# A change to a kernel

A Trainium2 kernel in Tile. Each change is traced through the code before it is run; then its result is given, and at the end why.

## The inputs

From the reference program:

~~~python
D_MODEL = 1024
BATCH = 1
SEQ = 1024
DEPTH = 2
CHUNK = 64
Q_BLOCK = 128
A_WIDTH = D_MODEL // 2
CONV_WIDTH = 31
B_WIDTH = D_MODEL // 2
LRU_BLOCKS = 8
LRU_BLOCK_DIM = B_WIDTH // LRU_BLOCKS
LRU_CONV_WIDTH = 4
LRU_C = 8.0
IN_WIDTH = 2 * A_WIDTH + 2 * B_WIDTH
DIFF_HEADS = D_MODEL // 128
DIFF_HEAD_DIM = 64
DIFF_V_DIM = 2 * DIFF_HEAD_DIM
QK_WIDTH = DIFF_HEADS * 2 * DIFF_HEAD_DIM
V_WIDTH = DIFF_HEADS * DIFF_V_DIM
ROPE_THETA = 10000.0
D_FF = ((8 * D_MODEL // 3 + 255) // 256) * 256
LN_EPS = 1e-5
DN_ALPHA = (2 * DEPTH) ** 0.25
DN_BETA = (8 * DEPTH) ** -0.25
N_EVEN = (DEPTH + 1) // 2
N_ODD = DEPTH // 2
NEG_INF = -1e30
kernel_name = 'hybrid_conv_lru_diffattn_streaming_encoder'
~~~

The reference program's inputs, by name, type and shape:

~~~text
x: float32 [1, 1024, 1024]
even_w_in: float32 [1, 1024, 2048]
even_b_in: float32 [1, 2048]
even_conv_w: float32 [1, 31, 512]
even_conv_b: float32 [1, 512]
even_cnorm_g: float32 [1, 512]
even_cnorm_b: float32 [1, 512]
even_lru_conv_w: float32 [1, 4, 512]
even_lru_conv_b: float32 [1, 512]
even_w_a: float32 [1, 8, 64, 64]
even_b_a: float32 [1, 512]
even_w_x: float32 [1, 8, 64, 64]
even_b_x: float32 [1, 512]
even_lru_lambda: float32 [1, 512]
even_w_out: float32 [1, 1024, 1024]
odd_w_qkv: float32 [1, 1024, 3072]
odd_lambda_q1: float32 [1, 64]
odd_lambda_k1: float32 [1, 64]
odd_lambda_q2: float32 [1, 64]
odd_lambda_k2: float32 [1, 64]
odd_subln_g: float32 [1, 128]
odd_w_out: float32 [1, 1024, 1024]
mix_ln_g: float32 [2, 1024]
mix_ln_b: float32 [2, 1024]
ffn_w_gate: float32 [2, 1024, 2816]
ffn_w_up: float32 [2, 1024, 2816]
ffn_w_down: float32 [2, 2816, 1024]
ffn_ln_g: float32 [2, 1024]
ffn_ln_b: float32 [2, 1024]
~~~

## The kernel

This version passes the check below. Parts that the changes do not touch are left out, as marked.

~~~python
import math
from collections import deque
import numpy as np
import concourse.bass as bass
import concourse.tile as tile
from concourse import mybir
F32 = mybir.dt.float32
F32R = mybir.dt.float32r
AF = mybir.ActivationFunctionType
ALU = mybir.AluOpType
AX = mybir.AxisListType
PSUM = bass.MemoryType.PSUM
DRAM = bass.MemoryType.DRAM
P = 128
S = 1024
D = 1024
KT = 8
HALF = 512
NPAGE = 35
MM = 215.7
PG = 1024
HALO = 32
NSMALL = 856
D_FF = 2816
NFF = D_FF // P
NCH = NFF // 2
EPS = 1e-5
ALPHA = 4 ** 0.25
LINIT = 0.8 - 0.6 * math.exp(-0.3)
NH = 8
class _Fake:
    def __getattr__(self, n):
        return self
    def __call__(self, *a, **k):
        return self
    def __getitem__(self, k):
        return self
    def __enter__(self):
        return self
    def __exit__(self, *a):
        return False
FAKE = _Fake()
class Page:
    def __init__(self, tile, r, kind, idx):
        self.tile, self.r, self.kind, self.idx = tile, r, kind, idx
class Bank:
    def __init__(self, i, ap):
        self.i, self.ap = i, ap
class Unit:
    def __init__(self, raw):
        self.raw, self.lo, self.hi = raw, None, None
SETS = {"Exp": ("exp",), "Tanh": ("exp", "sigmoid", "gelu", "silu"), "Sigmoid": ("sigmoid",), "Sqrt": ("sqrt",),
        "Gelu_apprx_tanh": ("gelu",), "Silu": ("silu",)}
class Order:
    ENGINES = ("pe", "act", "dve", "pool", "sp")
    def __init__(self, tc):
        self.tc = tc
        self.ops = []
        self.cells = {}
        self.users = {}
        self.tag_now = {}
        self.memo = {}
        self.before = {}
    def region(self, ap):
        key = (ap.offset, ap.ap, ap.name if ap.name.startswith(("SM", "PS")) else len(ap.tensor.shape) > 2)
        if ap.name.startswith("xt"):
            key += (1,)
        got = self.memo.get(key)
        if got is None:
            pat = ap.ap
            if ap.tensor.space == DRAM:
                g, pat, off, quads = 512, ap.ap, ap.offset, (0,)
            else:
# ... lines 74 to 80 left out
            starts = [off]
            run = 1
            for i, (st, n) in enumerate(pat):
                if i == len(pat) - 1 and st == 1:
                    run = n
                elif st:
                    starts = [s + st * j for s in starts for j in range(n)]
            cols = set()
            for s in starts:
                cols.update(range(s // g, (s + run - 1) // g + 1))
            if g == 512 and ap.tensor.space != DRAM:
                cols = range(min(cols), max(cols) + 1)
            got = self.memo[key] = tuple(c * 4 + q for c in cols for q in quads)
        return got
    def touch(self, i, deps, ap, write):
        name = ap.name
        if name.startswith(("in_", "out_")) or not hasattr(ap.tensor, "tag"):
            return
        tile = self.cells.get(name)
        if tile is None:
            tile = self.cells[name] = {}
            tag = ap.tensor.tag
            old = self.tag_now.get(tag)
            self.tag_now[tag] = name
            self.users[name] = set()
            if old:
                self.before[name] = old
        self.users[name].add(i)
        psum = name.startswith("PS")
        for c in self.region(ap):
            e = tile.get(c)
            if e is None:
                e = tile[c] = [None, []]
                for u in self.users.get(self.before.get(name), ()):
                    deps.setdefault(u, 0)
            if e[0] is not None and e[0] != i:
                if write:
                    deps.setdefault(e[0], 0)
                else:
                    deps[e[0]] = 1
            if write or psum:
                for r in e[1]:
                    if r != i:
                        deps.setdefault(r, 0)
                e[0], e[1] = i, []
            else:
                e[1].append(i)
    def note(self, eng, name, ins, a, k):
        i = len(self.ops)
        deps = {}
        aps = [x for x in (*a, *k.values()) if hasattr(x, "ap") and hasattr(x, "tensor")]
        out = a[0] if a else k["out"]
        outs = [out] + [k[x] for x in ("accum_out",) if x in k]
        reads = [x for x in aps if not any(x is o for o in outs)]
        for x in reads:
            self.touch(i, deps, x, False)
        for x in outs:
            self.touch(i, deps, x, True)
# ... lines 139 to 190 left out
    def lag(self, p, o, raw):
        if p.dma:
            return 1070 if o.eng == "pe" else 910
        if p.eng == o.eng:
            return (127 if p.eng == "dve" else 100 if p.eng in ("act", "pool") else 0) if raw else 0
        return {"pe": 197, "act": 140, "dve": 130, "pool": 75, "sp": 0}[p.eng] + (self.margin if o.eng == "pe" else 0)
    def solve(self):
# ... lines 198 to 219 left out
        free = dict.fromkeys(self.ENGINES, 0.0)
        ready = {e: [] for e in self.ENGINES}
        order = {e: [] for e in self.ENGINES}
# ... lines 223 to 231 left out
        while done < n:
# ... lines 233 to 274 left out
            for j, raw in succ[i]:
                est[j] = max(est[j], end + self.lag(o, ops[j], raw))
                left[j] -= 1
                if not left[j]:
                    ready[ops[j].eng].append(j)
                    dirty.add(ops[j].eng)
            done += 1
        self.total = max(free.values())
        return order
    margin = 70
    patience = 1500
    switch = 3000
    def apply(self):
        info = mybir.DependencyInfo(mybir.DependencyClass.NoSync, mybir.DependencyReason.DATA)
        for seq in self.solve().values():
            for a, b in zip(seq, seq[1:]):
                self.tc.add_manual_dep(self.ops[b].ins, self.ops[a].ins.name, info, reason="order")
        for name, old in self.before.items():
            a = self.ops[min(self.users[old], key=lambda i: self.start[i])]
            for i in self.users[name]:
                if not any(d in self.users[name] for d in self.ops[i].deps):
                    self.tc.add_manual_dep(self.ops[i].ins, a.ins.name, info, reason="page")
class Op:
    __slots__ = ("i", "ins", "eng", "deps", "cost", "table", "dma", "label")
    def __init__(self, i, ins, eng, deps):
        self.i, self.ins, self.eng, self.deps = i, ins, eng, deps
class Engine:
    def __init__(self, order, name, e):
        self.order, self.name, self.e = order, name, e
    def __getattr__(self, op):
        f = getattr(self.e, op)
        def call(*a, **k):
            r = f(*a, **k)
            self.order.note(self.name, op, r.ins, a, k)
            return r
        return call
class Core:
    def __init__(self, order, nc):
        for attr, name in (("tensor", "pe"), ("scalar", "act"), ("vector", "dve"), ("gpsimd", "pool"), ("sync", "sp")):
            setattr(self, attr, Engine(order, name, getattr(nc, attr)))
class Trunk:
    def __init__(self, tc, io, order=None, lead0=4, lead1=4, ratio1=1.75, ratio2=0.6, pool_a=9, pool_b=14):
        self.dry = order is None
        self.tc = FAKE if self.dry else tc
        self.rec = None if self.dry else Order(tc)
        self.nc = FAKE if self.dry else Core(self.rec, tc.nc)
        self.io = FAKE if self.dry else io
        self.lead0, self.lead1 = lead0, lead1
        self.ratio1, self.ratio2 = ratio1, ratio2
        self.pool_a, self.pool_b = pool_a, pool_b
        self.order = [] if self.dry else order
        self.next_use = 0
        self.next_load = 0
        self.loaded = {}
        self.live = 0
        self.cap = 4
        self.reserve = 0
        self.unsplit = 0
        self.ahead = 1
    def setup(self, sb, ps, dr):
        if self.dry:
            sb = ps = dr = FAKE
        self.sb = sb
        self.count = 0
        self.PS = ps.tile([P, 8, 512], F32, name="PS")
        self.qk_d = dr.tile([NH, 2, 2, P, S], F32, name="qk_d")
        self.v_d = dr.tile([2, S, D], F32, name="v_d")
        self.r_d = dr.tile([HALF, D], F32, name="r_d")
        self.SM = sb.tile([P, NSMALL], F32, name="SM")
        self.nsmall = 0
        self.rings = {}
        self.ident = self.small(P)
        self.nc.sync.dma_start(self.ident, self.io["eye"])
        self.free = deque(range(NPAGE))
        self.ring_h = {False: deque(), True: deque()}
        self.carved = {False: {}, True: {}}
        self.want = {False: 2, True: 3}
        self.xt = [sb.tile([P, KT * S], F32R, name=f"xt{i}") for i in range(2)]
        self.XTH, self.XTL = [x.rearrange("p (k t) -> p k t", k=KT) for x in self.xt]
        self.ring_x = deque()
        self.banks = deque(range(8))
    def small(self, n):
        self.nsmall += n
        assert self.nsmall <= NSMALL
        return self.SM[:, self.nsmall - n:self.nsmall]
    def ring(self, name, n, bufs):
        if name not in self.rings:
            self.rings[name] = [[self.small(n) for _ in range(bufs)], 0]
        r = self.rings[name]
        r[1] += 1
        return r[0][r[1] % bufs]
    def alloc(self, r=False, width=PG):
        assert self.free, "no page left"
        i = self.free.popleft()
        self.count += 1
        t = self.sb.tile([P, width], F32R if r else F32, tag=f"g{i}", name=f"g{i}_{self.count}")
        return Page(t, r, "g", i)
    def halloc(self, r=False):
        ring, carved = self.ring_h[r], self.carved[r]
        if not ring or (len(carved) < self.want[r] and len(self.free) > self.reserve):
            g = self.alloc(r)
            carved[g.idx] = [Page(g.tile[:, i * HALF:(i + 1) * HALF], r, "h", g.idx) for i in range(2)]
            ring.extend(carved[g.idx])
        return ring.popleft()
    def xalloc(self):
        return self.ring_x.popleft() if self.ring_x else self.halloc(True)
    def lend(self):
        for i in range(16):
            t = self.xt[i // 8][:, (i % 8) * S + HALF:(i % 8 + 1) * S]
            self.ring_x.append(Page(t, True, "x", i))
    def release(self, *pages):
        for p in pages:
            if p.kind == "g":
                self.free.append(p.idx)
            elif p.kind == "x":
                self.ring_x.append(p)
            else:
                ring, carved = self.ring_h[p.r], self.carved[p.r]
                ring.append(p)
                if len(carved) > self.want[p.r] and all(x in ring for x in carved[p.idx]):
                    for x in carved.pop(p.idx):
                        ring.remove(x)
                    self.free.append(p.idx)
    def pg(self, page):
        return page.tile.bitcast(F32) if page.r else page.tile
    def pr(self, page):
        assert page.r
        return page.tile
    def bank(self):
        i = self.banks.popleft()
        return Bank(i, self.PS[:, i, :])
    def unbank(self, *banks):
        for b in banks:
            self.banks.append(b.i)
    def unit_src(self, key):
        io = self.io
        kind = key[0]
        if kind == "win":
            return io["even_w_in"][0][:, key[1] * P:(key[1] + 1) * P], "col"
        if kind == "wout0":
            return io["even_w_out"][0][key[1] * P:(key[1] + 1) * P, :], "row"
        if kind == "gate":
            return io["ffn_w_gate"][key[1]][:, key[2] * P:(key[2] + 1) * P], "col"
        if kind == "up":
            return io["ffn_w_up"][key[1]][:, key[2] * P:(key[2] + 1) * P], "col"
        if kind == "down":
            return io["ffn_w_down"][key[1]][key[2] * P:(key[2] + 1) * P, :], "row"
        if kind == "qk":
            m, h = key[1], key[2]
            return io["odd_w_qkv"][0][:, m * D + h * P:m * D + (h + 1) * P], "col"
# ... lines 425 to 430 left out
    def load(self, key):
        nc = self.nc
        src, form = self.unit_src(key)
        u = Unit(self.alloc())
        raw = self.pg(u.raw)
        if form == "col":
            nc.sync.dma_start(raw.rearrange("p (k c) -> p k c", k=KT), src.rearrange("(k p) c -> p k c", p=P))
        elif form == "two":
            nc.sync.dma_start(raw.rearrange("p (k c) -> p k c", k=2), src.rearrange("(k p) c -> p k c", p=P))
        else:
            nc.sync.dma_start(raw, src)
        return u
    def ready(self, u):
        if u.hi is None:
            u.hi, u.lo = self.alloc(True), self.alloc(True)
            self.split(self.pr(u.hi), self.pr(u.lo), self.pg(u.raw))
            self.release(u.raw)
            self.unsplit -= 1
    def split(self, hi, lo, src):
        self.nc.scalar.copy(hi, src)
        self.nc.vector.tensor_tensor(lo, src, hi.bitcast(F32), ALU.subtract)
    def prefetch(self, n=9999):
        if self.dry:
            return
        while (self.next_load < min(n, len(self.order)) and self.live < self.cap
               and len(self.free) >= 3 + 2 * self.unsplit + self.reserve):
            self.fetch()
    def fetch(self):
        self.loaded[self.next_load] = self.load(self.order[self.next_load])
        self.next_load += 1
        self.live += 1
        self.unsplit += 1
    def get(self, *key):
        if self.dry:
            self.order.append(key)
            return FAKE
        i = self.next_use
        assert self.order[i] == key, (self.order[i], key)
        if i not in self.loaded:
            assert i == self.next_load
            self.fetch()
        self.next_use += 1
        u = self.loaded.pop(i)
        self.ready(u)
        self.prefetch()
        for n in range(i + 1, i + 1 + self.ahead):
            if n in self.loaded:
                self.ready(self.loaded[n])
        return u
    def drop(self, *units):
        if self.dry:
            return
        for u in units:
            self.release(u.lo, u.hi)
            self.live -= 1
        self.prefetch()
    def three(self, out, ah, al, bh, bl, start, stop):
        mm = self.nc.tensor.matmul
        mm(out, ah, bh, start=start, stop=False)
        mm(out, ah, bl, start=False, stop=False)
        mm(out, al, bh, start=False, stop=stop)
    def colmul(self, bank, u, h):
        self.run(self.colmul_g(bank, u, h))
    def colmul_g(self, bank, u, h):
        wh = self.pr(u.hi).rearrange("p (k c) -> p k c", k=KT)
        wl = self.pr(u.lo).rearrange("p (k c) -> p k c", k=KT)
        ts = slice(h * HALF, (h + 1) * HALF)
        for k in range(KT):
            self.three(bank.ap, wh[:, k, :], wl[:, k, :], self.XTH[:, k, ts], self.XTL[:, k, ts], k == 0, k == KT - 1)
            if k % 2:
                yield 6 * MM
    def run(self, g):
        for _ in g:
            pass
    def bcast(self, vec):
        p = self.alloc()
        self.nc.sync.dma_start(self.pg(p), vec.partition_broadcast(P))
        return p
    def layer_norm(self, r, g, b):
        nc = self.nc
        st = self.ring("st", 12, 4)
        mv = self.ring("mv", 4, 4)
        for i in range(2):
            nc.vector.bn_stats(st[:, 6 * i:6 * i + 6], r[:, i * 512:(i + 1) * 512])
        nc.vector.bn_aggr(mv[:, 0:2], st)
        nc.gpsimd.tensor_scalar(mv[:, 2:3], mv[:, 1:2], EPS, 1.0, ALU.add, ALU.mult)
        nc.gpsimd.tensor_tensor(mv[:, 3:4], mv[:, 2:3], self.mhalf, ALU.pow)
        nc.vector.scalar_tensor_tensor(r, r, mv[:, 0:1], self.pg(g), ALU.subtract, ALU.mult)
        nc.vector.scalar_tensor_tensor(r, r, mv[:, 3:4], self.pg(b), ALU.mult, ALU.add)
    def transpose_in(self, src, t):
        nc = self.nc
        for j in range(2):
            bk = self.bank()
            for i in range(4):
                k = 4 * j + i
                nc.tensor.transpose(bk.ap[:, i * P:(i + 1) * P], src[:, k * P:(k + 1) * P], self.ident)
            b3 = bk.ap.rearrange("p (k t) -> p k t", k=4)
            hi = self.XTH[:, 4 * j:4 * j + 4, t * P:(t + 1) * P]
            lo = self.XTL[:, 4 * j:4 * j + 4, t * P:(t + 1) * P]
            self.split(hi, lo, b3)
            self.unbank(bk)
    def constants(self):
        nc, io = self.nc, self.io
# ... lines 534 to 544 left out
        s1, s2 = self.pg(pa)[:, :P], self.pg(pb)[:, :P]
# ... lines 546 to 570 left out
    def vec(self, name, i=0):
        c = self.col[name] + i if not self.dry else 0
        return self.v1[:, c:c + 1]
    def mixer_constants(self):
        nc, io = self.nc, self.io
# ... lines 576 to 602 left out
        hi, lo = self.alloc(True), self.alloc(True)
# ... lines 604 to 606 left out
    def load_x(self, t, page):
        self.nc.sync.dma_start(self.pg(page), self.io["x"][0][t * P:(t + 1) * P, :])
    def glu(self, i, h, bv, bg):
        nc = self.nc
        s = self.halloc()
        nc.scalar.activation(self.pg(s), bg.ap, AF.Sigmoid, bias=self.vec("even_b_in", 4 + i))
        g = self.pg(self.Y[h][i])[:, HALO * h:HALO * h + HALF]
        nc.vector.scalar_tensor_tensor(g, bv.ap, self.vec("even_b_in", i), self.pg(s), ALU.add, ALU.mult)
        self.unbank(bv, bg)
        if h == 0:
            nc.vector.tensor_copy(self.pg(self.Y[1][i])[:, 0:HALO], g[:, HALF - HALO:HALF])
        self.release(s)
    def cv(self, h, i):
        w = HALF + HALO * h
        return self.pg(self.Y[h][i])[:, w:w + HALF]
    def xb(self, h, i):
        return self.pg(self.X[h][i])[:, 0:HALF]
    def ge(self, h, i):
        return self.pg(self.X[h][i])[:, HALF:]
# ... lines 626 to 630 left out
        def wcol(s):
            c = (30 - s) * 4 + i
            return self.v2[:, c:c + 1]
        def span(s):
            a = 0 if h else s
            return slice(a, HALF), g[:, off + a - s:off + HALF - s]
        pages = [self.cring[n % len(self.cring)] for n in range(self.cnext, self.cnext + 4)]
# ... lines 638 to 662 left out
    def conv_mean(self, h):
        nc = self.nc
        v = [self.cv(h, i) for i in range(4)]
        bm = self.bank()
        for i in range(4):
            nc.tensor.matmul(bm.ap, self.ones, v[i], start=i == 0, stop=i == 3)
        for i in range(4):
            nc.vector.tensor_sub(v[i], v[i], bm.ap)
        self.unbank(bm)
    def conv_var(self, h):
        nc = self.nc
        v = [self.cv(h, i) for i in range(4)]
        sq = [self.halloc() for _ in range(2)]
        self.bvar = self.bank()
        for i in range(4):
            q = self.pg(sq[i % 2])
            nc.scalar.activation(q, v[i], AF.Square)
            nc.tensor.matmul(self.bvar.ap, self.ones, q, start=i == 0, stop=i == 3)
        self.release(*sq)
    def conv_scale(self, h):
        nc = self.nc
        v = [self.cv(h, i) for i in range(4)]
        sd, rs = self.halloc(), self.halloc()
        nc.scalar.activation(self.pg(sd), self.bvar.ap, AF.Sqrt, bias=self.epsc)
        self.unbank(self.bvar)
        nc.vector.reciprocal(self.pg(rs), self.pg(sd))
        for i in range(4):
            nc.vector.tensor_mul(v[i], v[i], self.pg(rs))
            nc.scalar.activation(v[i], v[i], AF.Silu, bias=self.vec("even_cnorm_b", i), scale=self.vec("even_cnorm_g", i))
        self.release(sd, rs)
    def conv_out(self, h):
        ts = slice(h * HALF, (h + 1) * HALF)
        for i in range(4):
            self.split(self.XTH[:, i, ts], self.XTL[:, i, ts], self.cv(h, i))
# ... lines 697 to 699 left out
        hi, lo = self.bd
# ... lines 701 to 818 left out
        self.reserve = 0
# ... lines 820 to 843 left out
    def gate_in(self, i, h):
        u = self.get("win", 8 + i)
        bk = self.bank()
        self.colmul(bk, u, h)
        self.drop(u)
        self.nc.scalar.activation(self.ge(h, i), bk.ap, AF.Identity, bias=self.vec("even_b_in", 8 + i))
        self.unbank(bk)
    def conv_half_b(self):
        self.release(*self.cring)
        self.conv_mean(1)
        self.conv_var(1)
        self.conv_scale(1)
        self.conv_out(1)
        self.release(*self.Y[1])
    def rowmul(self, h, units, ks, first, done=None):
        nc = self.nc
        for t in range(4 * h, 4 * h + 4):
# ... lines 861 to 868 left out
            if done:
                done(t)
    def accumulate(self, t, cs, bk, first):
        nc = self.nc
        r = self.pg(self.r[t])[:, cs]
        if first:
            nc.vector.scalar_tensor_tensor(r, r, ALPHA, bk.ap, ALU.mult, ALU.add)
        else:
            nc.vector.tensor_add(r, r, bk.ap)
        self.unbank(bk)
    def layer0_out(self, h):
        for t in range(4 * h, 4 * h + 4):
            self.r[t] = self.alloc()
            self.load_x(t, self.r[t])
        parts = (0, 1) if h == 0 else (1, 0)
        for n, part in enumerate(parts):
            us = [self.get("wout0", 4 * part + i) for i in range(4)]
            def done(t):
                self.layer_norm(self.pg(self.r[t]), *self.gb)
            self.rowmul(h, us, range(4 * part, 4 * part + 4), n == 0, done if n else None)
            self.drop(*us)
    def turn(self, h):
        for t in range(4 * h, 4 * h + 4):
            self.transpose_in(self.pg(self.r[t]), t)
    def ff_up(self, h, us):
# ... lines 894 to 914 left out
        return out
    def ff_down(self, h, acts, units, first, done=None):
        n = len(acts)
        for t in range(4 * h, 4 * h + 4):
# ... lines 919 to 930 left out
        for hi, lo in acts:
            self.release(hi, lo)
    def ups(self, l, c, now=True):
        keys = [(kind, l, 2 * c + f) for f in range(2) for kind in ("gate", "up")]
        return [self.get(*k) if now else (lambda k=k: self.get(*k)) for k in keys]
    def downs(self, l, c):
        return [self.get("down", l, 2 * c + f) for f in range(2)]
    def ffn_lead(self, l, lead, hook=None):
        self.pend = None
        for c in range(lead):
            a = yield from self.ff_up(0, self.ups(l, c, False))
            if hook:
                hook(c)
            if self.pend:
                ds = self.downs(l, self.pend[0])
                yield from self.ff_down(0, self.pend[1], ds, self.pend[0] == 0)
                self.drop(*ds)
            self.pend = (c, a)
    def ffn(self, l, lead, turn_b, turn_a, done):
        run = self.run
# ... lines 951 to 981 left out
    def values(self, g, h):
        us = [self.get("v", g, u) for u in range(4)]
        for t in range(4 * h, 4 * h + 4):
            tok = slice(t * P, (t + 1) * P)
            bk = self.bank()
            for k in range(KT):
                wh = self.pr(us[k // 2].hi).rearrange("p (k c) -> p k c", k=2)[:, k % 2, :]
                wl = self.pr(us[k // 2].lo).rearrange("p (k c) -> p k c", k=2)[:, k % 2, :]
                self.three(bk.ap, self.XTH[:, k, tok], self.XTL[:, k, tok], wh, wl, k == 0, k == KT - 1)
                if k % 2:
                    yield 6 * MM
            hi, lo = self.halloc(True), self.halloc(True)
            self.split(self.pr(hi), self.pr(lo), bk.ap)
            self.unbank(bk)
            for i, x in enumerate((hi, lo)):
                self.nc.sync.dma_start(self.v_d[i, tok, g * 512:(g + 1) * 512], self.pg(x))
            self.release(hi, lo)
        self.drop(*us)
    def rope(self, h):
        nc = self.nc
        cos, sin = self.pg(self.cs[0]), self.pg(self.cs[1])
        for m in range(2):
            u = self.get("qk", m, h)
            x, rot = self.alloc(), self.alloc()
            xv, rv = self.pg(x), self.pg(rot)
            for hf in range(2):
                bk = self.bank()
                yield from self.colmul_g(bk, u, hf)
                nc.scalar.activation(xv[:, hf * HALF:(hf + 1) * HALF], bk.ap, AF.Identity, scale=1.0 if m else 0.125)
                self.unbank(bk)
            self.drop(u)
            for b in range(4):
                nc.sync.dma_start(rv[32 * b:32 * b + 32, :], xv[32 * (b ^ 1):32 * (b ^ 1) + 32, :])
            nc.gpsimd.tensor_tensor(rv, rv, sin, ALU.mult)
            nc.vector.tensor_mul(xv, xv, cos)
            nc.vector.tensor_add(xv, xv, rv)
            self.release(rot)
            for hf in range(2):
                cs = slice(hf * HALF, (hf + 1) * HALF)
                pages = self.halloc(True), self.halloc(True)
                self.split(self.pr(pages[0]), self.pr(pages[1]), xv[:, cs])
                if hf or m:
                    for i, p in enumerate(pages):
                        nc.sync.dma_start(self.qk_d[h, m, i][:, cs], self.pg(p))
                if hf:
                    self.release(*pages)
                else:
                    self.qk[h, m] = pages
            self.release(x)
    def load_qk(self, h):
        k = []
        for i in range(2):
            k.append([])
            for hf in range(2):
                p = self.xalloc()
                self.nc.sync.dma_start(self.pg(p), self.qk_d[h, 1, i][:, hf * HALF:(hf + 1) * HALF])
                k[i].append(p)
        q = []
        for i in range(2):
            p = self.xalloc()
            self.nc.sync.dma_start(self.pg(p), self.qk_d[h, 0, i][:, HALF:])
            q.append(p)
        return q, k
    def load_v(self, h, half):
        vs = []
        for i in range(2):
            vs.append([])
            for hf in range(half + 1):
                p = self.xalloc()
                self.nc.sync.dma_start(self.pg(p).rearrange("p (k c) -> p k c", k=4),
                                       self.v_d[i, hf * HALF:(hf + 1) * HALF, h * P:(h + 1) * P]
                                       .rearrange("(k p) c -> p k c", p=P))
                vs[i].append(p)
        return vs
    def scores(self, hd, pr, i):
        nc = self.nc
        qb = 2 * pr["j"] + i
        n = P * (qb + 1)
        if qb < 4:
            b = 2 * (qb % 2)
            sc = [self.PS[:, b + m, :] for m in range(2)]
            both = self.PS[:, b:b + 2, 0:n]
        else:
            sc = [self.PS[:, 2 * m:2 * m + 2, :].rearrange("p b c -> p (b c)") for m in range(2)]
            both = self.PS[:, 0:4, :].rearrange("p (m b) c -> p m (b c)", m=2)[:, :, 0:n]
        q = [self.pr(x) for x in hd["q"]]
        qs = slice(qb % 4 * P, (qb % 4 + 1) * P)
        for s0 in range(0, n, 512):
            s1 = min(s0 + 512, n)
            k = [self.pr(x[s0 // 512])[:, 0:s1 - s0] for x in hd["k"]]
            for a, b in ((0, 0), (0, 1), (1, 0)):
                for m in range(2):
                    ms = slice(64 * m, 64 * m + 64)
                    nc.tensor.matmul(sc[m][:, s0:s1], q[a][ms, qs], k[b][ms, :], start=a + b == 0, stop=a == 1)
        nc.vector.memset(both[0:64, :, n - 64:n], -1e30)
        w = self.ring("att", 8, 6)
        nb, ss = w[:, 0:2], w[:, 2:4]
        nc.vector.tensor_reduce(nb, both, AX.X, ALU.max, negate=True)
        alloc = self.halloc if n <= HALF else self.alloc
        p = [alloc(), alloc()]
        for m in range(2):
            nc.scalar.activation(self.pg(p[m])[:, 0:n], sc[m][:, 0:n], AF.Exp, bias=nb[:, m:m + 1],
                                 accum_out=ss[:, m:m + 1])
        nc.vector.reciprocal(w[:, 4:5], ss[:, 1:2])
        nc.vector.scalar_tensor_tensor(w[:, 5:6], ss[:, 0:1], self.neglam, w[:, 4:5], ALU.mult, ALU.mult)
        nc.vector.scalar_tensor_tensor(w[:, 6:7], ss[:, 0:1], EPS, ss[:, 0:1], ALU.mult, ALU.mult)
        p0, p1 = self.pg(p[0])[:, 0:n], self.pg(p[1])[:, 0:n]
        nc.vector.scalar_tensor_tensor(p0, p1, w[:, 5:6], p0, ALU.mult, ALU.add)
        self.release(p[1])
        pr["p"].append(p[0])
        pr["e"].append(w[:, 6:7])
        yield 6 * MM * n / 512
    def attn_turn(self, pr, b):
        j = pr["j"]
        bk = self.bank()
        blocks = [(0, 2 * b), (1, 2 * b), (0, 2 * b + 1), (1, 2 * b + 1)]
        if b == j:
            blocks.pop(2)
        for c, (i, kt) in enumerate(blocks):
            self.nc.tensor.transpose(bk.ap[:, c * P:(c + 1) * P], self.pg(pr["p"][i])[:, kt * P:(kt + 1) * P], self.ident)
        n = P * len(blocks)
        hi, lo = self.halloc(True), self.halloc(True)
        self.split(self.pr(hi)[:, 0:n], self.pr(lo)[:, 0:n], bk.ap[:, 0:n])
        self.unbank(bk)
        pr["a"][b] = (hi, lo)
        if b == j:
            self.release(*pr["p"])
        yield MM * n / 256
    def attn_v(self, pr, b):
        j = pr["j"]
        if b == 0:
            pr["o"] = self.bank()
        o = pr["o"].ap
        hi, lo = pr["a"].pop(b)
        vh, vl = [self.pr(x[b // 2]).rearrange("p (k c) -> p k c", k=4) for x in pr["hd"]["v"]]
        kt = 2 * b % 4
        self.three(o[:, 0:256], vh[:, kt, :], vl[:, kt, :], self.pr(hi)[:, 0:256], self.pr(lo)[:, 0:256], b == 0, False)
        kt += 1
        if b == j:
            self.three(o[:, 128:256], vh[:, kt, :], vl[:, kt, :], self.pr(hi)[:, 256:384], self.pr(lo)[:, 256:384],
                       False, True)
        else:
            self.three(o[:, 0:256], vh[:, kt, :], vl[:, kt, :], self.pr(hi)[:, 256:512], self.pr(lo)[:, 256:512],
                       False, False)
        self.release(hi, lo)
        if b == j:
            self.attn_gain(pr)
        yield 3 * MM
    def attn_gain(self, pr):
        nc = self.nc
        o = pr["o"].ap[:, 0:256]
        ob, sq = self.halloc(True), self.halloc()
        oh, ol = self.pr(ob)[:, 0:256], self.pr(ob)[:, 256:512]
        nc.scalar.activation(oh, o, AF.Identity, scale=self.gsub)
        nc.scalar.activation(self.pg(sq)[:, 0:256], o, AF.Square)
        nc.vector.scalar_tensor_tensor(ol, o, self.gsub, oh.bitcast(F32), ALU.mult, ALU.subtract)
        self.unbank(pr["o"])
        pr["ob"], pr["sq"] = ob, sq
    def attn_rms(self, pr):
# ... lines 1141 to 1143 left out
        for i in range(2):
            nc.tensor.matmul(bk.ap[:, 2 * i:2 * i + 2], self.pg(pr["sq"])[:, i * P:(i + 1) * P], self.one2, start=True, stop=True)
        for i in range(2):
            nc.vector.scalar_tensor_tensor(rs[:, i:i + 1], bk.ap[:, 2 * i:2 * i + 1], 1.0 / P, pr["e"][i], ALU.mult, ALU.add)
# ... lines 1148 to 1151 left out
        pr["rs"] = rs
        yield 100
    def attn_out(self, pr, i, dh):
        nc = self.nc
        hd = pr["hd"]
        if "u" not in hd:
            hd["u"] = self.get("wout1", hd["h"])
        u = hd["u"]
        t = 2 * pr["j"] + i
        cs = slice(dh * 512, (dh + 1) * 512)
        oh, ol = self.pr(pr["ob"])[:, i * P:(i + 1) * P], self.pr(pr["ob"])[:, 256 + i * P:256 + (i + 1) * P]
        bk = self.bank()
        self.three(bk.ap, oh, ol, self.pr(u.hi)[:, cs], self.pr(u.lo)[:, cs], True, True)
        r = self.pg(self.r[t])[:, cs]
        rs = pr["rs"][:, 2 + i:3 + i]
        if dh:
            s = self.halloc()
            nc.scalar.activation(self.pg(s), bk.ap, AF.Identity, scale=rs)
            nc.gpsimd.tensor_tensor(r, r, self.pg(s), ALU.add)
# ... lines 1171 to 1173 left out
        self.unbank(bk)
        if i == 1 and dh == 1:
            self.release(pr["ob"])
            if pr["j"] % 2:
                self.drop(u)
        yield 3 * MM
    def attention_constants(self):
        nc, io = self.nc, self.io
        t = self.halloc()
        lv = self.pg(t)
        for i, name in enumerate(("odd_lambda_q1", "odd_lambda_k1", "odd_lambda_q2", "odd_lambda_k2")):
            nc.sync.dma_start(lv[:, 64 * i:64 * i + 64], io[name][0].partition_broadcast(P))
        self.lam = self.small(4)
        for m in range(2):
            nc.vector.tensor_mul(lv[:, 256 + 64 * m:320 + 64 * m], lv[:, 128 * m:128 * m + 64], lv[:, 128 * m + 64:128 * m + 128])
            nc.vector.tensor_reduce(self.lam[:, m:m + 1], lv[:, 256 + 64 * m:320 + 64 * m], AX.X, ALU.add)
        nc.scalar.activation(self.lam[:, 0:2], self.lam[:, 0:2], AF.Exp)
        nc.vector.tensor_sub(self.lam[:, 2:3], self.lam[:, 1:2], self.lam[:, 0:1])
        self.neglam = self.lam[:, 3:4]
        nc.vector.tensor_scalar(self.neglam, self.lam[:, 2:3], -LINIT, 1.0, ALU.add, ALU.mult)
        self.release(t)
        self.gsub = self.small(1)
        nc.vector.tensor_scalar(self.gsub, self.vec("odd_subln_g"), 1.0 - LINIT, 0.0, ALU.mult, ALU.add)
    def attention(self):
        heads = list(range(NH))
        pairs = [(half, h, j) for half in range(2) for h in heads for j in (2 * half, 2 * half + 1)]
        first = pairs[0]
        hd = {"h": first[1], "half": 0, "v": self.load_v(first[1], 0)}
        nxt = None
        prev = prev2 = None
        def follow(i):
            if i + 1 < len(pairs) and pairs[i + 1][1] != pairs[i][1]:
                half, h, _ = pairs[i + 1]
                return half, h
            return None
        def steps(pr, pr2):
            out = []
            if pr2:
                out.append(self.attn_rms(pr2))
            seq = []
            if pr:
                j = pr["j"]
                ts = [self.attn_turn(pr, b) for b in range(j + 1)]
                vs = [self.attn_v(pr, b) for b in range(j + 1)]
                for b in range(j + 1):
                    seq.append(ts[b])
                    if b:
                        seq.append(vs[b - 1])
                seq.append(vs[j])
            ds = [self.attn_out(pr2, i, dh) for i in range(2) for dh in range(2)] if pr2 else []
            n = max(len(seq), 1)
            k = 0
            for a, x in enumerate(seq):
                out.append(x)
                while k < len(ds) and (k + 1) * n <= (a + 1) * len(ds):
                    out.append(ds[k])
                    k += 1
            out += ds[k:]
            return out
        for idx in range(len(pairs) + 2):
            cur = None
            fill = steps(prev, prev2)
            mid = len(fill) // 2
            if idx < len(pairs):
                half, h, j = pairs[idx]
                new = j % 2 == 0
                if new:
                    if nxt:
                        hd, nxt = nxt, None
                    if half == 0:
                        hd["q"], hd["k"] = self.qk.pop((h, 0)), [[x] for x in self.qk.pop((h, 1))]
                    nn = pairs[idx + 2] if idx + 2 < len(pairs) else None
                    if nn:
                        nxt = {"h": nn[1], "half": nn[0]}
                        if nn[0]:
                            nxt["q"], nxt["k"] = self.load_qk(nn[1])
                        if nn[0] == 0:
                            nxt["v"] = self.load_v(nn[1], nn[0])
                cur = {"hd": hd, "j": j, "p": [], "e": [], "a": {}}
                yield from self.scores(hd, cur, 0)
                for f in fill[:mid]:
                    yield from f
                yield from self.scores(hd, cur, 1)
                if not new:
                    self.release(*hd["q"], *[x for y in hd["k"] for x in y])
                for f in fill[mid:]:
                    yield from f
            else:
                for f in fill:
                    yield from f
            if prev and prev["j"] % 2:
                self.release(*[x for y in prev["hd"]["v"] for x in y])
                if hd is not prev["hd"] and "v" not in hd:
                    hd["v"] = self.load_v(hd["h"], 1)
            if prev2 and prev2["hd"]["h"] == heads[-1]:
                for i in range(2):
                    self.layer_norm(self.pg(self.r[2 * prev2["j"] + i]), *self.gb)
                if prev2["j"] == 1:
                    yield None
            prev, prev2 = cur, prev
    def layer1(self):
        nc, io = self.nc, self.io
        run = self.run
        self.cap = 5
        self.ahead = 2
        self.reserve = 2
        self.want = {False: 2, True: 3}
        self.cs = (self.alloc(), self.alloc())
        nc.sync.dma_start(self.pg(self.cs[0]), io["cos"])
        nc.sync.dma_start(self.pg(self.cs[1]), io["sin"])
        self.attention_constants()
        run(self.values(0, 0))
        self.turn(1)
        for t in range(4, 8):
            r = self.pg(self.r[t])
            nc.gpsimd.tensor_scalar(r, r, ALPHA, 0.0, ALU.mult, ALU.add)
            nc.sync.dma_start(self.r_d[(t - 4) * P:(t - 3) * P, :], r)
            self.release(self.r.pop(t))
        run(self.values(1, 0))
        self.qk = {}
        run(self.rope(0))
        run(self.rope(1))
        self.take_banks(4)
        self.want = {False: 4, True: 8}
        self.cap = 3
        self.gb = (self.bcast(io["mix_ln_g"][1]), self.bcast(io["mix_ln_b"][1]))
        att = self.attention()
        def rest():
            for h in range(2, NH):
                yield from self.rope(h)
            self.release(*self.cs)
            yield from self.values(0, 1)
            yield from self.values(1, 1)
        main = rest()
        self.mix(att, main, self.ratio1)
        run(main)
        self.lend()
        for t in range(4, 8):
            self.r[t] = self.alloc()
            nc.sync.dma_start(self.pg(self.r[t]), self.r_d[(t - 4) * P:(t - 3) * P, :])
        def lead():
            self.turn(0)
            yield 16 * 107
            yield from self.ffn_lead(1, self.lead1)
        main = lead()
        self.mix(att, main, self.ratio2)
        self.release(*self.gb)
        self.give_banks(4)
        run(main)
    def mix(self, side, main, ratio):
        debt = 0.0
        for c in side:
            if c is None:
                return
            debt += c * ratio
            while debt > 0:
                m = next(main, None)
                if m is None:
                    break
                debt -= m
    def take_banks(self, n):
        for i in range(n):
            self.banks.remove(i)
    def give_banks(self, n):
        self.banks.extend(range(n))
    def emit(self, stop=99):
        nc, io = self.nc, self.io
# ... lines 1341 to 1349 left out
        def lru_b(n):
            if n < 2:
                for i in range(2):
                    self.lru_gate(2 * n + i, 1)
            elif n == 2:
                self.release(*self.bd)
                self.lru_decay(1)
                self.lru_scan(1)
                self.release(*self.X[1])
        def done(t):
            self.layer_norm(self.pg(self.r[t]), *self.gb)
        def done_out(t):
            done(t)
            nc.sync.dma_start(io["out"][0][t * P:(t + 1) * P, :], self.pg(self.r[t]))
        def turn_a():
            self.turn(0)
            for t in range(4):
                r = self.pg(self.r[t])
                nc.gpsimd.tensor_scalar(r, r, ALPHA, 0.0, ALU.mult, ALU.add)
        self.cap = 8
        self.ahead = 4
# ... lines 1371 to 1385 left out
        self.ahead = 4
        self.run(self.ffn(1, self.lead1, lambda: self.turn(1), lambda: None, done_out))
_INS = ['x', 'even_w_in', 'even_b_in', 'even_conv_w', 'even_conv_b', 'even_cnorm_g', 'even_cnorm_b', 'even_lru_conv_w',
# ... lines 1389 to 1391 left out
def rope_tables():
    inv = (10000.0 ** (-np.arange(0, 64, 2, dtype=np.float64) / 64)).astype(np.float32)
    ang = (np.arange(S, dtype=np.float32)[None, :] * inv[:, None]).astype(np.float32)
    cos, sin = np.cos(ang).astype(np.float32), np.sin(ang).astype(np.float32)
    return np.concatenate([cos] * 4), np.concatenate([-sin, sin] * 2)
def trunk(tc, io, stop=99, dbg=None, **par):
    first = Trunk(None, None, **par)
    first.setup(None, None, None)
    first.emit(stop)
    with tc.tile_pool(name="sb", bufs=1) as sb, tc.tile_pool(name="ps", bufs=1, space=PSUM) as ps, \
            tc.tile_pool(name="dr", bufs=1, space=DRAM) as dr:
        k = Trunk(tc, io, first.order, **par)
        k.setup(sb, ps, dr)
        k.emit(stop)
        if dbg:
            dbg(k)
        k.rec.apply()
def kernel(**inputs):
# ... lines 1410 to 1412 left out
    arrays, io = {}, {}
# ... lines 1414 to 1418 left out
    for name, a in arrays.items():
        io[name] = nc.dram_tensor(f"in_{name}", a.shape, mybir.dt.from_np(a.dtype), kind="ExternalInput").ap()
    io["out"] = nc.dram_tensor("out_x", (1, S, D), F32, kind="ExternalOutput").ap()
# ... lines 1422 to 1426 left out
~~~

## The check

Each version is built for the chip and then run in the instruction-level simulator with its race detector on. The run must end, and the outputs must be finite and agree with the reference within bounds. A version can fail by a data race, a semaphore race, a deadlock, NaN or inf, wrong values, a read of memory that it has not written, or a refusal by the build. The simulator fills memory that was never written with NaN and refuses most reads of bytes that still belong to an earlier tile. Tile gives a tile its slot at its first write; tiles of one tag take their slots in the order in which the code first writes them, while other ready work may be reordered; a deadlock over slots is found when the kernel is built.

## Change 1, to the kernel above

~~~diff
--- before.py
+++ after.py
@@ -94,7 +94,7 @@
         return got
     def touch(self, i, deps, ap, write):
         name = ap.name
-        if name.startswith(("in_", "out_")) or not hasattr(ap.tensor, "tag"):
+        if not hasattr(ap.tensor, "tag"):
             return
         tile = self.cells.get(name)
         if tile is None:
@@ -313,7 +313,7 @@
         for attr, name in (("tensor", "pe"), ("scalar", "act"), ("vector", "dve"), ("gpsimd", "pool"), ("sync", "sp")):
             setattr(self, attr, Engine(order, name, getattr(nc, attr)))
 class Trunk:
-    def __init__(self, tc, io, order=None, lead0=4, lead1=4, ratio1=1.75, ratio2=0.6, pool_a=9, pool_b=14):
+    def __init__(self, tc, io, order=None, lead0=4, lead1=4, ratio1=2.1, ratio2=0.6, pool_a=9, pool_b=14):
         self.dry = order is None
         self.tc = FAKE if self.dry else tc
         self.rec = None if self.dry else Order(tc)
@@ -337,7 +337,8 @@
         self.sb = sb
         self.count = 0
         self.PS = ps.tile([P, 8, 512], F32, name="PS")
-        self.qk_d = dr.tile([NH, 2, 2, P, S], F32, name="qk_d")
+        self.q_d = dr.tile([NH, 2, 2, 64, S], F32, name="q_d")
+        self.k_d = dr.tile([NH, 2, P, S], F32, name="k_d")
         self.v_d = dr.tile([2, S, D], F32, name="v_d")
         self.r_d = dr.tile([HALF, D], F32, name="r_d")
         self.SM = sb.tile([P, NSMALL], F32, name="SM")
@@ -376,11 +377,16 @@
             carved[g.idx] = [Page(g.tile[:, i * HALF:(i + 1) * HALF], r, "h", g.idx) for i in range(2)]
             ring.extend(carved[g.idx])
         return ring.popleft()
-    def xalloc(self):
-        return self.ring_x.popleft() if self.ring_x else self.halloc(True)
+    def pair(self):
+        return self.ring_x.popleft() if self.ring_x else self.alloc(True)
+    def two(self, p, r=False):
+        t = p.tile if p.kind == "x" else p.tile.rearrange("p (b t) -> p b t", b=2)
+        return t if r else t.bitcast(F32)
+    def part(self, p, b):
+        return self.pr(p) if p.kind == "h" else self.two(p, True)[:, b, :]
     def lend(self):
-        for i in range(16):
-            t = self.xt[i // 8][:, (i % 8) * S + HALF:(i % 8 + 1) * S]
+        for i in range(8):
+            t = (self.XTH, self.XTL)[i // 4][:, 2 * (i % 4):2 * (i % 4) + 2, HALF:]
             self.ring_x.append(Page(t, True, "x", i))
     def release(self, *pages):
         for p in pages:
@@ -474,7 +480,7 @@
         self.ready(u)
         self.prefetch()
         for n in range(i + 1, i + 1 + self.ahead):
-            if n in self.loaded:
+            if n in self.loaded and len(self.free) >= 2 + self.reserve:
                 self.ready(self.loaded[n])
         return u
     def drop(self, *units):
@@ -1018,40 +1024,45 @@
             self.release(rot)
             for hf in range(2):
                 cs = slice(hf * HALF, (hf + 1) * HALF)
-                pages = self.halloc(True), self.halloc(True)
-                self.split(self.pr(pages[0]), self.pr(pages[1]), xv[:, cs])
-                if hf or m:
-                    for i, p in enumerate(pages):
-                        nc.sync.dma_start(self.qk_d[h, m, i][:, cs], self.pg(p))
-                if hf:
-                    self.release(*pages)
-                else:
-                    self.qk[h, m] = pages
+                hi, lo = self.halloc(True), self.halloc(True)
+                self.split(self.pr(hi), self.pr(lo), xv[:, cs])
+                for i, p in enumerate((hi, lo)):
+                    if m:
+                        nc.sync.dma_start(self.k_d[h, i][:, cs], self.pg(p))
+                    else:
+                        for g in range(2):
+                            nc.sync.dma_start(self.q_d[h, g, g ^ i][:, cs], self.pg(p)[64 * g:64 * g + 64, :])
+                self.release(hi, lo)
             self.release(x)
-    def load_qk(self, h):
+        self.roped = h
+    def load_qk(self, h, half):
+        nc = self.nc
+        q = self.pair()
+        nc.sync.dma_start(self.two(q), self.q_d[h][:, :, :, half * HALF:(half + 1) * HALF].rearrange("g i p t -> (i p) g t"))
         k = []
-        for i in range(2):
-            k.append([])
-            for hf in range(2):
-                p = self.xalloc()
-                self.nc.sync.dma_start(self.pg(p), self.qk_d[h, 1, i][:, hf * HALF:(hf + 1) * HALF])
-                k[i].append(p)
-        q = []
-        for i in range(2):
-            p = self.xalloc()
-            self.nc.sync.dma_start(self.pg(p), self.qk_d[h, 0, i][:, HALF:])
-            q.append(p)
-        return q, k
+        for hf in range(half + 1):
+            p = self.pair()
+            src = self.k_d[h, 0][:, hf * HALF:(hf + 1) * HALF].rearrange("(g p) t -> p g t", g=2)
+            for i in range(2):
+                nc.sync.dma_start(self.two(p)[64 * i:64 * i + 64], src)
+            k.append(p)
+        if half:
+            kl = self.pair()
+            nc.sync.dma_start(self.two(kl), self.k_d[h, 1].rearrange("p (b t) -> p b t", b=2))
+        else:
+            kl = self.halloc(True)
+            nc.sync.dma_start(self.pg(kl), self.k_d[h, 1][:, 0:HALF])
+        return {"q": q, "k": k, "kl": kl}
     def load_v(self, h, half):
         vs = []
         for i in range(2):
-            vs.append([])
+            p = self.pair() if half else self.halloc(True)
             for hf in range(half + 1):
-                p = self.xalloc()
-                self.nc.sync.dma_start(self.pg(p).rearrange("p (k c) -> p k c", k=4),
+                dst = self.two(p)[:, hf, :] if half else self.pg(p)
+                self.nc.sync.dma_start(dst.rearrange("p (k c) -> p k c", k=4),
                                        self.v_d[i, hf * HALF:(hf + 1) * HALF, h * P:(h + 1) * P]
                                        .rearrange("(k p) c -> p k c", p=P))
-                vs[i].append(p)
+            vs.append(p)
         return vs
     def scores(self, hd, pr, i):
         nc = self.nc
@@ -1064,15 +1075,17 @@
         else:
             sc = [self.PS[:, 2 * m:2 * m + 2, :].rearrange("p b c -> p (b c)") for m in range(2)]
             both = self.PS[:, 0:4, :].rearrange("p (m b) c -> p m (b c)", m=2)[:, :, 0:n]
-        q = [self.pr(x) for x in hd["q"]]
+        q = self.two(hd["q"], True)
         qs = slice(qb % 4 * P, (qb % 4 + 1) * P)
         for s0 in range(0, n, 512):
             s1 = min(s0 + 512, n)
-            k = [self.pr(x[s0 // 512])[:, 0:s1 - s0] for x in hd["k"]]
-            for a, b in ((0, 0), (0, 1), (1, 0)):
-                for m in range(2):
-                    ms = slice(64 * m, 64 * m + 64)
-                    nc.tensor.matmul(sc[m][:, s0:s1], q[a][ms, qs], k[b][ms, :], start=a + b == 0, stop=a == 1)
+            k = self.two(hd["k"][s0 // 512], True)[:, :, 0:s1 - s0]
+            kl = self.part(hd["kl"], s0 // 512)[:, 0:s1 - s0]
+            for m in range(2):
+                nc.tensor.matmul(sc[m][:, s0:s1], q[:, m, qs], k[:, m, :], start=True, stop=False)
+            for m in range(2):
+                ms = slice(64 * m, 64 * m + 64)
+                nc.tensor.matmul(sc[m][:, s0:s1], q[ms, m, qs], kl[ms, :], start=False, stop=True)
         nc.vector.memset(both[0:64, :, n - 64:n], -1e30)
         w = self.ring("att", 8, 6)
         nb, ss = w[:, 0:2], w[:, 2:4]
@@ -1090,7 +1103,7 @@
         self.release(p[1])
         pr["p"].append(p[0])
         pr["e"].append(w[:, 6:7])
-        yield 6 * MM * n / 512
+        yield 4 * MM * n / 512
     def attn_turn(self, pr, b):
         j = pr["j"]
         bk = self.bank()
@@ -1113,7 +1126,7 @@
             pr["o"] = self.bank()
         o = pr["o"].ap
         hi, lo = pr["a"].pop(b)
-        vh, vl = [self.pr(x[b // 2]).rearrange("p (k c) -> p k c", k=4) for x in pr["hd"]["v"]]
+        vh, vl = [self.part(x, b // 2).rearrange("p (k c) -> p k c", k=4) for x in pr["hd"]["v"]]
         kt = 2 * b % 4
         self.three(o[:, 0:256], vh[:, kt, :], vl[:, kt, :], self.pr(hi)[:, 0:256], self.pr(lo)[:, 0:256], b == 0, False)
         kt += 1
@@ -1198,14 +1211,9 @@
         heads = list(range(NH))
         pairs = [(half, h, j) for half in range(2) for h in heads for j in (2 * half, 2 * half + 1)]
         first = pairs[0]
-        hd = {"h": first[1], "half": 0, "v": self.load_v(first[1], 0)}
+        hd = {"h": first[1], "half": 0, "v": self.load_v(first[1], 0), **self.load_qk(first[1], 0)}
         nxt = None
         prev = prev2 = None
-        def follow(i):
-            if i + 1 < len(pairs) and pairs[i + 1][1] != pairs[i][1]:
-                half, h, _ = pairs[i + 1]
-                return half, h
-            return None
         def steps(pr, pr2):
             out = []
             if pr2:
@@ -1238,31 +1246,33 @@
                 half, h, j = pairs[idx]
                 new = j % 2 == 0
                 if new:
+                    if half and not pairs[idx - 1][0]:
+                        yield None
+                        nxt = {"h": h, "half": 1, **self.load_qk(h, 1)}
                     if nxt:
                         hd, nxt = nxt, None
-                    if half == 0:
-                        hd["q"], hd["k"] = self.qk.pop((h, 0)), [[x] for x in self.qk.pop((h, 1))]
-                    nn = pairs[idx + 2] if idx + 2 < len(pairs) else None
-                    if nn:
-                        nxt = {"h": nn[1], "half": nn[0]}
-                        if nn[0]:
-                            nxt["q"], nxt["k"] = self.load_qk(nn[1])
-                        if nn[0] == 0:
-                            nxt["v"] = self.load_v(nn[1], nn[0])
+                ahead = idx + (2 if half else 1)
+                if new == bool(half) and ahead < len(pairs) and pairs[ahead][0] == half:
+                    nn = pairs[ahead][1]
+                    while self.roped < nn:
+                        next(self.main)
+                    nxt = {"h": nn, "half": half, **self.load_qk(nn, half)}
+                    if not half:
+                        nxt["v"] = self.load_v(nn, 0)
                 cur = {"hd": hd, "j": j, "p": [], "e": [], "a": {}}
                 yield from self.scores(hd, cur, 0)
                 for f in fill[:mid]:
                     yield from f
                 yield from self.scores(hd, cur, 1)
                 if not new:
-                    self.release(*hd["q"], *[x for y in hd["k"] for x in y])
+                    self.release(hd["q"], *hd["k"], hd["kl"])
                 for f in fill[mid:]:
                     yield from f
             else:
                 for f in fill:
                     yield from f
             if prev and prev["j"] % 2:
-                self.release(*[x for y in prev["hd"]["v"] for x in y])
+                self.release(*prev["hd"]["v"])
                 if hd is not prev["hd"] and "v" not in hd:
                     hd["v"] = self.load_v(hd["h"], 1)
             if prev2 and prev2["hd"]["h"] == heads[-1]:
@@ -1290,7 +1300,6 @@
             nc.sync.dma_start(self.r_d[(t - 4) * P:(t - 3) * P, :], r)
             self.release(self.r.pop(t))
         run(self.values(1, 0))
-        self.qk = {}
         run(self.rope(0))
         run(self.rope(1))
         self.take_banks(4)
@@ -1304,13 +1313,14 @@
             self.release(*self.cs)
             yield from self.values(0, 1)
             yield from self.values(1, 1)
-        main = rest()
-        self.mix(att, main, self.ratio1)
-        run(main)
+        self.main = rest()
+        self.mix(att, self.main, self.ratio1)
+        run(self.main)
         self.lend()
         for t in range(4, 8):
             self.r[t] = self.alloc()
             nc.sync.dma_start(self.pg(self.r[t]), self.r_d[(t - 4) * P:(t - 3) * P, :])
+        self.mix(att, iter(()), 0)
         def lead():
             self.turn(0)
             yield 16 * 107
~~~

### Trace

1. The diff in order.
- `touch` drops the `in_`/`out_` name test.
- `ratio1` goes from 1.75 to 2.1.
- `qk_d` becomes `q_d` [8,2,2,64,1024] and `k_d` [8,2,128,1024].
- `xalloc` becomes `pair`, `two` and `part`; `lend` gives 8 pages shaped [128,2,512] instead of 16 halves.
- `get` readies units ahead only when 2 + `reserve` pages are free.
- `rope` stores every q and k half to DRAM and sets `self.roped`.
- `load_qk` and `load_v` use full pages.
- `scores` issues four matmuls per 512 columns instead of six.
- `attn_v` selects v through `part`.
- `attention` reorders its loads, adds a `yield None` and calls `next(self.main)`.
- `layer1` adds a third `mix`.

2. `touch`: are kernel inputs now tracked by mistake? The remaining test is `hasattr(ap.tensor, "tag")`. Inputs come from `nc.dram_tensor`, not from a pool. If one did carry a tag, it would only gain ordering edges, since inputs are only read and output rows are written once each. No dependency is lost.

3. `q_d` layout. For `i` = 0 (hi) and 1 (lo), the write goes to `self.q_d[h, g, g ^ i]` from partitions 64g..64g+63. So slot (g, s) holds hi when s = g and lo otherwise. The load's `"g i p t -> (i p) g t"` merges i (stride 65536) with p (stride 1024), and 64·1024 = 65536, so the merge is legal. The destination `two(q)` is [128,2,512], and the source is [128,2,512]. In column group m, partitions 64m.. hold q-hi of map m and the other 64 hold q-lo of map m.

4. `k` layout. `src` is k-hi as [64 p, 2 g, 512 t]. It is copied to partitions 0..63 and to 64..127. `k[:, m, :]` therefore holds k-hi of map m twice. The first matmul, K = 128, gives qhi·khi + qlo·khi. The second, `q[ms, m, qs]` with `kl[ms, :]`, gives qhi·klo of map m, because rows 64m of group m are hi. The three products equal the former three; only the order of summation changes.

5. PSUM for scores. For qb < 4, `sc[m]` is bank b+m, with n ≤ 512. For qb = 4, n = 640: s0 = 0 covers 512 columns in banks 0 and 2, and s0 = 512 covers 128 columns in banks 1 and 3. Each bank gets one `start=True` followed by one `start=False`, so no open group is cleared. Could different row tiles meet in one bank? The two K = 64 matmuls use rows 0..63 and 64..127, but they write different banks. The K = 128 matmul into the same bank occupies all rows, so it cannot run beside a 64-row tile. The Trainium skill's tensor engine page also says matmuls start and complete in program order. The hazard does not arise.

6. Operand forms. Both matmul operands start at the same partition (0, or 64m). `two(..., True)` keeps F32R, and `two(...)` bitcasts to F32 for the DMA, as `pg` did for the previous stores and loads. DMA destinations step partitions in dim 0 only, as in [128, 2, 512] for q and [64, 2, 512] for k-hi.

7. `lend`: i = 0..3 gives XTH k pairs (0,1)..(6,7), tokens 512..1023, and i = 4..7 the same in XTL. Is that region still read? `run(self.main)` precedes `lend`, so `rope` and `values(·,1)` are traced. The later `turn(0)` and `ffn_lead` use tokens 0..511. Overlaps with earlier readers are recorded accesses of the same xt tile.

8. Loads in `attention`.
- idx 0 uses the initial dict: v, q, k and kl of head 0, after `rope(0)` and `rope(1)` ran.
- idx 1: `new` is False and `half` 0, so the test holds; ahead = 2, head 1, `roped` = 1 is enough.
- idx 3: head 2 drives `next(self.main)` until `roped` = 2. `rope` sets that after its last store is traced, so the load follows its writes. `self.main` is assigned before `att` first runs, and it is not itself running when called.
- idx 15: `pairs[16][0]` = 1, so there is no load.
- idx 16: `yield None`, then head 0 half 1 is loaded into `hd`; ahead = 18 loads head 1.
- idx 30: ahead = 32 is out of range.

9. v in half 1. At idx 16, `hd` has no `"v"`. `prev` is pair 15 with j = 1, so at the end v is released and `load_v(hd["h"], 1)` is traced. Its first use is at idx 17, in `steps(prev, …)`. The same holds at idx 18, where prev has j = 3. `part(x, b // 2)`: half 0 has b ≤ 1 on an "h" page; half 1 has b up to 3 and index 1 of a pair whose two parts were written. Every byte read has a writer.

10. The Nones. The first `mix` ends at idx 16. The second, with an empty iterator and ratio 0, leaves debt at 0 and ends at idx 17, when `prev2` is pair 15 and the layer norms of r[2] and r[3] are traced; r[0] and r[1] were done at idx 16. `turn(0)` then reads normalised r[0..3]. The dry pass follows the same yields, so the `get` keys match.

11. Pages: could `assert self.free` fire? In half 1, q, k and kl take 4 pages per head, two heads give 8, and v takes 2 more, so 10 against 8 lent; two come from the 35. Formerly 12 + 4 halves fitted the 16 lent exactly. Half 0 falls the other way, since roped heads no longer hold SBUF pages until used. r takes 8, `gb` 2, probabilities up to 5, carved halves at most 12 at `want`, the extra pairs 2: 29, leaving 6 for units. `prefetch` and the new `get` test back off when free pages are few, and carving stops at `reserve` unless a ring is empty. The demand of `ff_up` and the constants is in lines left out, so the total cannot be formed; this stays a risk, not a finding.

12. Banks. `take_banks(4)` leaves banks 4..7. Forced `next(self.main)` runs at the head of an iteration, when `pr["o"]` has been returned by `attn_gain`; `rope` or `values` holds one bank across yields. There is room.

13. Tag reuse and DRAM. Full pages are freed and reallocated through the same tag chain, with `before` edges to all former users. `q_d` and `k_d` stores and loads are tile accesses tracked for RAW, and each DRAM region is written once.

14. Weighing. No layout, ordering or written-bytes fault was found. The riskiest new access is the 128-row q/k product, closed by `g ^ i` together with the doubled k-hi copy. The remaining exposure is page exhaustion in half 1, which would be a build refusal. A pass is forecast.

Verdict before the run: it passes the check (chance of passing: 75 in 100).

### Result

The version passed the check.

## Why change 1 passed

A near version produced NaN or inf:

~~~text
NonfiniteError: k_d_65 has 65536 nan elements, 100%
~~~

From that version to this one:

~~~diff
--- before.py
+++ after.py
@@ -314,5 +314,5 @@
             setattr(self, attr, Engine(order, name, getattr(nc, attr)))
 class Trunk:
-    def __init__(self, tc, io, order=None, lead0=4, lead1=4, ratio1=1.75, ratio2=0.6, pool_a=9, pool_b=14):
+    def __init__(self, tc, io, order=None, lead0=4, lead1=4, ratio1=2.1, ratio2=0.6, pool_a=9, pool_b=14):
         self.dry = order is None
         self.tc = FAKE if self.dry else tc
@@ -1035,4 +1035,5 @@
                 self.release(hi, lo)
             self.release(x)
+        self.roped = h
     def load_qk(self, h, half):
         nc = self.nc
@@ -1254,4 +1255,6 @@
                 if new == bool(half) and ahead < len(pairs) and pairs[ahead][0] == half:
                     nn = pairs[ahead][1]
+                    while self.roped < nn:
+                        next(self.main)
                     nxt = {"h": nn, "half": half, **self.load_qk(nn, half)}
                     if not half:
@@ -1311,7 +1314,7 @@
             yield from self.values(0, 1)
             yield from self.values(1, 1)
-        main = rest()
-        self.mix(att, main, self.ratio1)
-        run(main)
+        self.main = rest()
+        self.mix(att, self.main, self.ratio1)
+        run(self.main)
         self.lend()
         for t in range(4, 8):
~~~

The easiest place to break was reading a head's q and k back from DRAM before they are written. Every half now goes through `q_d` and `k_d`, while `rope` for heads 2 to 7 sits in `rest()`, a generator that `mix` advances only as debt allows. In half 0, `load_qk` for head `nn` runs ahead, at the preceding head's second pair.

The deciding rule is the order of tracing. In `touch`, a read of a cell with `e[0]` None gets no producer edge, and Tile, which tracks dependencies by access history, likewise gives a load traced before its store no wait for that store. `while self.roped < nn: next(self.main)` prevents that: `self.roped = h` stands after the loop over m, so all stores of head `nn` are traced before its load.

The near version lacks that loop, the marker and `self.main`, and has ratio 1.75. Its message, `k_d_65 has 65536 nan elements, 100%`, fits: 64·2·512 for the k-hi source and 128·512 for the k-lo half are both 65536, and unwritten memory is NaN. Which of the two loads it was, and for which head, the message does not say. That `q_d` is not named fits `rope` doing m = 0 before m = 1, so likely it stopped part-way through a head. The higher ratio alone would guarantee nothing.

The trace in hindsight. The forecast was right. No step that the forecast rests on proved false; step 1's "`load_qk` and `load_v` use full pages" is too broad, since in half 0 `kl` and v are still half pages from `halloc`, as step 9 says of v. Step 8 decided it: "`rope` sets that after its last store is traced, so the load follows its writes" is exactly what the near version lacks. Step 14 nevertheless names the 128-row q/k product as the riskiest access; steps 3 and 4 close that one correctly, with `g ^ i` and the doubled k-hi.

The result settles step 11's open doubt: the build ran out of no page, though 10 pair pages stand against 8 lent. That step rested partly on the omitted `ff_up` and `constants` lines, and step 7 partly on `ff_up`. A run on the chip is not run.

To carry over. When on-chip values are moved to a DRAM round trip between two interleaved generators, check that the producer has been driven past its last store before the consumer's load is traced. A tracker that adds edges only to earlier writers cannot repair the opposite order.
